# A change to a kernel

A Trainium2 kernel in raw Bass. Each change is traced through the code before it is run; then its result is given, and at the end why.

## The inputs

From the reference program:

~~~python
D_MODEL = 1024
BATCH = 1
SEQ = 256
DEPTH = 2
HEAD_DIM = 64
NA_HEADS = 8
DIFF_HEADS = 4
GQA_Q_HEADS = 8
GQA_KV_HEADS = 2
BRANCH_WIDTH = 512
N_BRANCHES = 3
D_FF = 2816
GRID_W = 64
NA_WIN_ROWS = 8
NA_WIN_COLS = 16
WINDOW = 128
BLOCK = 128
T5_BUCKETS = 32
T5_MAX_DIST = 128
T5_HEADS = DIFF_HEADS + GQA_Q_HEADS
NEG_INF = -1e30
EPS = 1e-6
PROJ_SPLITS = (
    NA_HEADS * HEAD_DIM, NA_HEADS * HEAD_DIM, NA_HEADS * HEAD_DIM,
    DIFF_HEADS * 2 * HEAD_DIM, DIFF_HEADS * 2 * HEAD_DIM, DIFF_HEADS * 2 * HEAD_DIM,
    GQA_Q_HEADS * HEAD_DIM, GQA_KV_HEADS * HEAD_DIM, GQA_KV_HEADS * HEAD_DIM,
)
W_IN_COLS = sum(PROJ_SPLITS)
PROJ_OFFSETS = tuple(sum(PROJ_SPLITS[:i + 1]) for i in range(len(PROJ_SPLITS) - 1))
CHUNK = 64
N_MEM = 256
N_A_LAYERS = DEPTH // 2
N_B_LAYERS = DEPTH - N_A_LAYERS
MAIN_WIDTH = 3 * D_MODEL // 4
MEM_WIDTH = D_MODEL // 4
MIX_WIDTH = MAIN_WIDTH + MEM_WIDTH
HG_HEAD_DIM = 128
HG_HEADS = MAIN_WIDTH // HG_HEAD_DIM
MEM_HEADS = 4
def setup_inputs(seed=0):
    out = dict(first_inputs(seed))
    for name, value in second_inputs(seed + 1).items():
        if name != "x":
            out[name + "_2"] = value
    return out
def setup_inputs(seed=0):
    import zlib
    import numpy as np
    out = dict(_drawn_inputs(seed))
    spreads = {}
    factors = {'b_gate': 8.0,
     'na_rpb': 3.627,
     'diff_subln_g': 3.693,
     'gqa_sink': 8.0,
     'ffn1_norm_2': 4.724,
     'mix_norm_2': 3.891,
     'mem_norm_2': 8.0,
     'mem_q_gain_2': 8.0,
     'mem_k_gain_2': 8.0,
     'hgrn_o_gain_2': 5.566,
     'fox_q_gain_2': 25.037,
     'kv_norm_2': 8.0,
     'fox_f_bias_2': 5.952,
     'fox_k_gain_2': 21.96,
     'ffn2_norm_2': 5.561}
    for name, (base, spread) in spreads.items():
        noise = np.random.default_rng([zlib.crc32(name.encode()), seed]).standard_normal(out[name].shape)
        drawn = base * np.exp(spread * noise) if base else spread * noise
        out[name] = __import__('jax').numpy.asarray(drawn.astype(out[name].dtype))
    for name, factor in factors.items():
        out[name] = (out[name] * factor).astype(out[name].dtype)
    return out
~~~

## The kernel

This version passes the check below. Parts that the changes do not touch are left out, as marked.

~~~python
import math
from contextlib import ExitStack
import numpy as np
import concourse.bass as bass
from concourse import mybir
F32 = mybir.dt.float32
F32R = mybir.dt.float32r
ALU = mybir.AluOpType
ACT = mybir.ActivationFunctionType
AX_X = mybir.AxisListType.X
P = 128
D_MODEL = 1024
SEQ = 256
DEPTH = 2
D_FF = 2816
KT = D_MODEL // P
FT = D_FF // P
# ... lines 18 to 27 left out
C_ID, C_BLK, C_PRE, C_ONE, C_NAM, C_SEG, C_LEFT, C_HM, C_CAUS, C_HOT, C_GM, C_END = np.cumsum(
# ... lines 29 to 63 left out
class Place:
    def __init__(self):
# ... lines 66 to 68 left out
        self.x = 0
        self.n = 0
        self.h = 0
        self.f = 0
# ... lines 73 to 78 stand in the diff
        self.link = 0
    def use(self, bank):
        self.fill[bank] += 1
        return self.fill[bank]
# ... lines 83 to 91 left out
def mixed_transformer(nc, A, C, out):
    def k_tiles(w):
        return w.rearrange("(k p) n -> p k n", p=P)
    ffn_w = [(A["ffn_w_gate"][l, j], A["ffn_w_up"][l, j], A["ffn_w_down"][l, j])
             for l in range(DEPTH) for j in range(2)]
    ffn_w += [(A[j + "_w_gate_2"][l], A[j + "_w_up_2"][l], A[j + "_w_down_2"][l])
              for l in range(DEPTH) for j in ("ffn1", "ffn2")]
    PLAN = [("start",)]
    for l in range(DEPTH):
# ... lines 101 to 105 left out
    PLAN += [("stats", "both"), ("normed",), ("ffn", 4, R_MIX),
             ("stats", "values"), ("normed",), ("hgrn",), ("out", 2, R_FFN2),
             ("stats",), ("normed",), ("ffn", 5, R_KV),
             ("stats", "values"), ("normed",), ("kv", R_FFN1 + KT), ("normed",), ("ffn", 6, R_MIX + KT),
             ("stats",), ("normed",), ("fox",), ("out", 3, R_FFN2 + KT),
# ... lines 111 to 137 left out
        before = [("sums", j - 1, 0)] if j else []
# ... lines 139 to 166 left out
    rpb_tab = nc.dram_tensor("rpb_tab", [DEPTH, 120, P], F32).ap()
    gate_tab = nc.dram_tensor("gate_tab", [12, SEQ], F32).ap()
    with ExitStack() as ctx:
        def sb(name, shape, dt=F32):
            return ctx.enter_context(nc.sbuf_tensor(name, shape, dt))
        def sem(name):
            return ctx.enter_context(nc.semaphore(name))
        ring_base = (nc.sbuf_base + 31) // 32 * 32
        sb("weights", [P, RING * SLOT + 8])
        raw = nc.alloc_sbuf_tensor_at("raw", [P, RING, SLOT], F32, offset=ring_base)
# ... lines 177 to 183 stand in the diff
        accT = sb("accT", [P, 2, 2, SEQ])
        cst = sb("cst", [P, C_SEG])
        rows = sb("rows", [P, 2, P])
        cols = sb("cols", [P, 2, P])
        epsc = sb("epsc", [P, 1])
        memk = sb("memk", [P, DEPTH, 2, SEQ])
        memv = sb("memv", [P, DEPTH, TT, 2 * P])
        negm = sb("negm", [P, 2, 2, TT])
        ssum = sb("ssum", [P, 2, 2, TT])
        esnk = sb("esnk", [P, 2, 2, TT])
        rinv = sb("rinv", [P, 2, 2, TT])
        lamp = sb("lamp", [P, DEPTH, 4, HD])
        lamw = sb("lamw", [P, DEPTH, 8])
        sinkc = sb("sinkc", [P, DEPTH, 8])
        lbc = sb("lbc", [P, 4, 6])
        ARENA = 88 * 1024 + 32
# ... lines 200 to 205 stand in the diff
        sb("arena", [P, ARENA // 4])
        base = (base + 31) // 32 * 32
        def at(name, off, shape, dt=F32):
            n = 4
            for s in shape[1:]:
                n *= s
            assert off + n <= ARENA - 32, (name, off + n)
            return nc.alloc_sbuf_tensor_at(name, shape, dt, offset=base + off)
        K = 1024
        natl = at("natl", 0, [P, 2, TT, D_MODEL])
        hot = at("hot", 16 * K, [P, 1024])
        t5s = at("t5s", 20 * K, [P, 512])
        rpbp = at("rpbp", 22 * K, [P, DEPTH, P])
        hm = at("hm", 24 * K, [P, DEPTH, KT, 2 * SEQ], F32R)
        gmr = at("gmr", 56 * K, [16, P])
# ... lines 221 to 232 stand in the diff
        kdup = at("kdup", 24 * K, [P, 2, SEQ])
        vnat = at("vnat", 26 * K, [P, TT, 9 * P])
        gates = at("gates", 35 * K, [P, 24, SEQ])
# ... lines 236 to 240 left out
        mrg = at("mrg", 59 * K, [P, KT, 2 * SEQ], F32R)
# ... lines 242 to 259 left out
        yh = at("yh", 56 * K, [P, KT, 2 * SEQ], F32R)
        Lh = at("Lh", 72 * K, [P, 2, 2, TT, SEQ])
        PTh = at("PTh", 80 * K, [P, 2, 2, TT, SEQ])
        fq = at("fq", 0, [P, 6, SEQ])
        fg = at("fg", 6 * K, [P, 6, SEQ])
        fqm = at("fqm", 12 * K, [P, 2, SEQ])
        yf = at("yf", 14 * K, [P, KT, 2 * SEQ], F32R)
# ... lines 267 to 273 left out
        hkv = at("hkv", 58 * K, [P, KT, 2 * SEQ], F32R)
        caus = at("caus", 82 * K, [P, TT, SEQ])
        ps = ctx.enter_context(nc.psum_tensor("ps", [P, 8, 512], F32))
        ident, blk, pre, one = (cst[:, c:c + P] for c in (C_ID, C_BLK, C_PRE, C_ONE))
# ... lines 278 to 284 left out
        summed = sem("summed")
# ... lines 286 to 294 left out
        act_hi, act_lo = sem("act_hi"), sem("act_lo")
        down_done = sem("down_done")
        filled = [sem(f"filled{i}") for i in range(8)]
        drained = [sem(f"drained{i}") for i in range(8)]
# ... lines 299 to 304 stand in the diff
        hl_hi, seg_ready = sem("hl_hi"), sem("seg_ready")
        hs_half, hn_rs, hn_mul, hg_mul = sem("hs_half"), sem("hn_rs"), sem("hn_mul"), sem("hg_mul")
        bias_in = [sem(f"bias_in{i}") for i in range(8)]
        bias_masked = sem("bias_masked")
# ... lines 309 to 412 left out
        def _(pool):
# ... lines 414 to 424 left out
            pool.dma_start(lamp[:, :, :, :], bass.AP(lam.tensor, 0, [[0, P], [4 * HD, DEPTH], [HD, 4], [1, HD]])).then_inc(vec_in, 16)
            pool.dma_start(sinkc[:, :, :], bass.AP(A["gqa_sink"].tensor, 0, [[0, P], [8, DEPTH], [1, 8]])).then_inc(vec_in, 16)
            for l in range(DEPTH):
                pool.dma_start(rpbp[0:120, l, 48:79], A["na_rpb"][l].rearrange("h r c -> (h r) c")).then_inc(small_in, 16)
            pool.wait_ge(small_in, 16 * DEPTH)
# ... lines 430 to 479 left out
        def _(pe):
            n = Place()
            mm = nc.tensor.matmul
            def fill(b):
                if n.fill[b]:
                    pe.wait_ge(drained[b], n.fill[b])
                n.use(b)
            stats_due = []
            def statistics():
# ... lines 489 to 492 left out
                if what == "both":
                    mm(ps[:, 4, 0:SEQ], one, sqw[:, 0, :], start=True, stop=True)
                    mm(ps[:, 4, SEQ:], one, sq[:, 0, :], start=True, stop=True).then_inc(filled[4], 1)
# ... lines 496 to 503 left out
            def acc_bank(e):
                if not isinstance(e, int) or e >= 2:
                    pe.wait_ge(summed, e - 1)
# ... lines 507 to 532 left out
            def token_slot(g, e, bank, src, hooks=None, waits=None, whole=True):
# ... lines 534 to 557 left out
            def narrow_duo(g, rhs, waits, first):
# ... lines 559 to 565 left out
                for k in range(first, KT):
# ... lines 567 to 569 left out
                narrow(range(4, KT), g + 1, 1, rhs).then_inc(slot_done, 1)
            def slot(g, gr, e, er, rhs, nts=(0, 1), hooks=None, waits=None):
                weights(g)
                acc_bank(e)
                for k in range(KT):
# ... lines 575 to 577 left out
                    if hooks and k in hooks:
                        hooks[k]()
# ... lines 580 to 582 left out
            def duo(g, e, rhs, waits, first, second=4, order=tuple(range(KT))):
# ... lines 584 to 602 left out
            def turn_rows(src, cols_):
                fill(6)
                for t in range(TT):
                    for i in range(cols_):
# ... lines 607 to 614 stand in the diff
            for kind, *arg in PLAN:
                if kind == "start":
                    def turn_in(i, j):
                        for k in (2 * j, 2 * j + 1):
# ... lines 619 to 634 left out
                    for k in range(KT):
# ... lines 636 to 642 left out
                    for k in range(KT):
                        low_in(0, k)
                        for nt in range(2):
                            last = lower(ps[:, nt, :], 0, k * SEQ + nt * P, hm[:, 0, k, :], k == KT - 1)
# ... lines 647 to 656 left out
                    def token_factors():
# ... lines 658 to 661 left out
                        mm(ps[:, 3, :], one, diag[:, :, :].rearrange("p a n -> p (a n)"), start=True, stop=True).then_inc(filled[3], 1)
                    def later_vectors():
# ... lines 664 to 669 left out
                        mm(ps[0:12, 5, :], relb[:, :], hot[0:32, 0:512], start=True, stop=True).then_inc(filled[5], 1)
                    token_slot(1, 1, 2, hm[:, 0], {5: turn_x}, low_in_1, whole=False)
                    n.h = 2
                    slot(2, 2, 2, 2, hm[:, 1], hooks={4: token_factors}, waits=h_in)
# ... lines 674 to 681 left out
                elif kind == "ffn":
                    duo(n.g, n.e, h, h_in, 6)
                    if n.f == 0:
                        pe.wait_ge(mk_sq, 1)
                        for l, b in enumerate((7, 5)):
                            fill(b)
                            mm(ps[:, b, :], blk, qm[:, l].rearrange("p a n -> p (a n)"), start=True, stop=True).then_inc(filled[b], 1)
# ... lines 689 to 704 left out
                    for s in range(FT // 2):
                        weights(n.g + s)
                        r = (n.g + s) % RING
                        if s == 0:
                            for m in range(2):
                                pe.wait_ge(summed, n.e - 1 + m)
# ... lines 711 to 840 left out
                elif kind == "out":
                    rhs, waits = (mrg, mrg, yh, yf)[arg[0]], h_in
                    if arg[0] == 2:
                        def waits(k):
                            if k >= 6:
                                pe.wait_ge(drained[MEM_VALUES], mem_fill[0])
                            else:
# ... lines 848 to 851 left out
                                pe.wait_ge(y_lo, DEPTH + k // 2 + 1)
                    if arg[0] == 3:
                        def tiles(s, ks):
                            for k in ks:
                                if k >= 6:
                                    pe.wait_ge(drained[2], av_fill[k - 6])
                                else:
                                    pe.wait_ge(y_lo, DEPTH + 3 + k + 1)
# ... lines 860 to 883 left out
                    elif arg[0] == 2:
# ... lines 885 to 906 left out
                        pe.wait_ge(summed, n.e)
# ... lines 908 to 916 left out
                elif kind == "hgrn":
                    e0 = n.e
                    turn_fill, cross_fill, sums_fill = {}, {}, {}
                    def head(what, hh, t):
# ... lines 921 to 963 left out
                        elif what == "sums":
                            pe.wait_ge(summed, e0 + 3 * (hh // 2) + 3)
# ... lines 966 to 976 left out
                        else:
# ... lines 978 to 982 left out
                            mm(ps[:, b, :], one, root[:, :, :].rearrange("p a n -> p (a n)"), start=True, stop=True).then_inc(filled[b], 1)
# ... lines 984 to 1029 left out
                    for s in range(2, 13):
                        if s == 2:
                            qk_norm()
                        hooks = {2 * p + 1: (lambda p=p: turn_at(s, p)) for p in range(3)}
# ... lines 1034 to 1054 left out
                elif kind == "fox":
                    q0 = n.q
                    turned_fill, av_fill = {}, {}
                    def scores(u):
# ... lines 1059 to 1061 left out
                        pe.wait_ge(qn_done, q0 + u // 2 + 1)
                        queries, keys = (fqm[:, j, :], memk[:, 1, j, :]) if what == "mem" else (fq[:, j, :], fk[:, j, :])
                        for c in range(2):
                            rows_ = slice(HD * c, HD * c + HD)
                            fill(4 + c)
                            mm(ps[:, 4 + c, 0:SEQ], queries[rows_, P:], keys[rows_, :], start=True, stop=True)
                            m = SEQ if what == "mem" else P
                            mm(ps[:, 4 + c, SEQ:SEQ + m], queries[rows_, 0:P], keys[rows_, 0:m], start=True, stop=True)\
# ... lines 1070 to 1081 left out
                    def values(u):
# ... lines 1083 to 1090 left out
                        for c in range(2):
# ... lines 1092 to 1094 left out
                            mm(o, v_[:, 0, col], pt[:, 0:SEQ], start=True, stop=False, skip_group_check=True)
                            m = 0 if what == "mem" else P
                            last = mm(o[:, m:], v_[:, 1, col], pt[:, SEQ:2 * SEQ - m], start=False, stop=True, skip_group_check=True)
                        last.then_inc(filled[2], 1)
                    u0 = n.u
                    narrow_duo(n.g, h, h_in, 6)
                    for s in range(2, 7):
                        i = 2 * (s - 3)
# ... lines 1103 to 1111 stand in the diff
                        def logits_and_values(u):
                            scores(u)
# ... lines 1114 to 1120 stand in the diff
                    n.g += 7
                    n.e += 7
                    n.u += 8
# ... lines 1124 to 1140 left out
        def _(act_e):
# ... lines 1142 to 1157 left out
            def mean_log():
                n.use(4)
                act_e.wait_ge(filled[4], n.fill[4])
                if stats_due and stats_due[0] == "both":
                    fn(rstd[:, 0:SEQ], ps[:, 4, 0:SEQ], ACT.Ln, bias=gain(1, R_EPS), scale=1.0 / D_MODEL)
                    fn(rstdf[:, :], ps[:, 4, SEQ:], ACT.Ln, bias=epsc[:, 0:1], scale=1.0 / D_MODEL).then_inc(drained[4], 1)
                else:
                    m = SEQ + 2 if stats_due and stats_due[0] == "values" else SEQ
                    fn(rstd[:, 0:m], ps[:, 4, 0:m], ACT.Ln, bias=epsc[:, 0:1], scale=1.0 / D_MODEL).then_inc(drained[4], 1)
# ... lines 1167 to 1173 left out
            def norm_pair(j, row, x=None, src=xT, dst=h):
                act_e.wait_ge(x_ready, (n.x if x is None else x) + j + 1)
# ... lines 1176 to 1178 left out
            def squares(j, x=None):
                act_e.wait_ge(x_ready, (n.x if x is None else x) + j + 1)
                fn(sq[:, 2 * j:2 * j + 2, :], xT[:, 2 * j:2 * j + 2, :], ACT.Square).then_inc(sq_ready, 1)
            def copy_out(g, c, e, er, only=None):
# ... lines 1183 to 1186 left out
                if only is not None:
# ... lines 1188 to 1203 left out
                for b in drains:
                    act_e.wait_ge(drained[b], n.fill[b])
                fn(dst, dst, ACT.Exp, scale=-0.5).then_inc(done, 1)
# ... lines 1207 to 1216 stand in the diff
                n.use(b)
                flat = dst[:, :, :].rearrange("p a n -> p (a n)")
                rsqrt(flat, [(flat, ps[:, b, :])], HD, [b], qn_rs)
# ... lines 1220 to 1229 left out
            for kind, *arg in PLAN:
                if kind == "start":
                    def token_sums(i, ts=range(TT)):
                        act_e.wait_ge(nat_in[i], 16)
                        for t in ts:
                            fn(junk[:, :], natl[:, i, t, :], ACT.Square, accum_out=ssq[:, 2 * i + t:2 * i + t + 1]).then_inc(ssq_done, 1)
                            act_e.wait_ge(ssq_done, 2 * i + t + 1)
                    def mem_pair(l, j):
# ... lines 1238 to 1240 left out
                        for i in range(2):
                            k = 2 * j + i
                            last = fn(hm[:, l, k, 0:SEQ], ps[:, 4 + j, i * SEQ:(i + 1) * SEQ], ACT.Copy,
                                      scale=gmem[:, KT * l + k:KT * l + k + 1])
# ... lines 1245 to 1267 left out
                    fn(ssq[:, :], ssq[:, :], ACT.Ln, bias=epsc[:, 0:1], scale=1.0 / D_MODEL).then_inc(ssq_done, 1)
# ... lines 1269 to 1288 left out
                    fn(qm[:, 1], memk[:, 1], ACT.Square).then_inc(mk_sq, 1)
# ... lines 1290 to 1304 left out
                elif kind == "ffn":
                    q0 = FT // 2 * n.f
# ... lines 1307 to 1310 left out
                    if q0:
                        act_e.wait_ge(act_lo, q0)
                    def pair(i, j):
# ... lines 1314 to 1317 left out
                        if not isinstance(i, int) or i or q0:
                            act_e.wait_ge(act_lo, q0 + i)
                        copy_out(g + 1, c + 1, e + 1, er + 1)
                        split(g + 2 + AHEAD, gr + 2 + AHEAD)
                        act_e.wait_ge(prod_ready, q0 + i + 1)
# ... lines 1323 to 1383 left out
                elif kind == "mix":
# ... lines 1385 to 1425 left out
                    for s in range(27):
# ... lines 1427 to 1442 left out
                        else:
                            if s == 26:
                                Lw = Lmix[:, 0].rearrange("p c a n -> p (c a n)")
                                fn(Lw, sq[:, 4:8, :].rearrange("p a n -> p (a n)"), ACT.Square).then_inc(ho_sq, 1)
# ... lines 1447 to 1502 left out
                elif kind == "hgrn":
                    def head(what, hh, t):
# ... lines 1505 to 1526 left out
                        elif what == "sums":
# ... lines 1528 to 1534 left out
                            fn(root[:, hh % 2, :], ps[:, b, P:3 * P], ACT.Square).then_inc(drained[b], 1)
# ... lines 1536 to 1568 left out
                    for s in range(13):
# ... lines 1570 to 1586 left out
                        if s and part != 1:
                            act_e.wait_ge(summed, n.e + s + 1)
# ... lines 1589 to 1598 left out
                        if s == 1:
# ... lines 1600 to 1606 left out
                            fn(qn[:, :, :], qn[:, :, :], ACT.Exp, scale=-0.5).then_inc(qn_rs, 1)
# ... lines 1608 to 1617 left out
                elif kind == "kv":
                    for s in range(7):
# ... lines 1620 to 1633 left out
                        elif s == 5:
                            qk_squares(fk[:, 4:6, :], (acc_free, n.e + 3), free=1)
# ... lines 1636 to 1640 left out
                elif kind == "fox":
# ... lines 1642 to 1681 left out
                        upper_out(i - 2)
                    for s in range(7):
                        if s == 0:
# ... lines 1685 to 1693 stand in the diff
                            for d, b in ((qn, 3), (sq[:, 6:8, :], 7)):
                                act_e.wait_ge(filled[b], n.use(b))
                                fn(d[:, :, :].rearrange("p a n -> p (a n)"), ps[:, b, :], ACT.Ln, bias=epsc[:, 0:1],
                                   scale=1.0 / HD).then_inc(drained[b], 1)
                            for d, b in ((qn, 3), (sq[:, 6:8, :], 7)):
# ... lines 1699 to 1705 stand in the diff
                                qk_roots((qn, sq[:, 6:8, :])[s - 3], 3)
                            if s == 4:
                                nc.scalar.preload_act_table_set("exp_and_others")
# ... lines 1709 to 1713 left out
                        if s == 3:
                            qk_squares(fq[:, 4:6, :], (summed, n.e + 4), sq[:, 6:8, :], 1)
                        if s >= 4:
                            act_e.wait_ge(summed, n.e + s + 1)
# ... lines 1718 to 1730 left out
        def _(dve):
            n = Place()
            v = nc.vector
            def link(ins):
                n.link += 1
                ins.then_inc(dve_link, 1)
                dve.wait_ge(dve_link, n.link)
            def split(g, gr):
# ... lines 1739 to 1741 left out
                v.tensor_tensor(wlo[:, gr % RING, :], raw[:, gr % RING, :], whi[:, gr % RING, :].bitcast(F32), ALU.subtract)\
# ... lines 1743 to 1745 left out
            def add_up(dst, c, e, er, cr=None, scaled=True, root=None):
                dve.wait_ge(acc_copied, c + 1)
                v.tensor_tensor(dst, acc(er), accT[:, (c if cr is None else cr) % 2], ALU.add).then_inc(summed, 1)
                dve.wait_ge(summed, e + 1)
                if not scaled:
                    return
                if root is None:
                    dve.wait_ge(rstd_ready, n.n)
                v.tensor_tensor(dst, dst, rstd2 if root is None else root, ALU.mult).then_inc(acc_free, 1)
            def token_taken(c, e):
                dve.wait_ge(acc_copied, c + 1)
                dve.wait_ge(summed, e)
                v.memset(tick[:, 0:1], 0.0).then_inc(summed, 1)
                dve.wait_ge(acc_free, e)
                v.memset(tick[:, 1:2], 0.0).then_inc(acc_free, 1)
            rstd2 = bass.AP(rstd[:, :].tensor, rstd[:, :].offset, [rstd[:, :].ap[0], [0, 2], [1, SEQ]])
            def norm_pair(j, row, src=xT, dst=h):
                dve.wait_ge(h_hi, 4 * n.h + j + 1)
                for k in (2 * j, 2 * j + 1):
                    last = v.scalar_tensor_tensor(dst[:, k, SEQ:], src[:, k, :], gain(0, row + k), dst[:, k, 0:SEQ].bitcast(F32),
                                                  ALU.mult, ALU.subtract)
                last.then_inc(h_lo, 1)
            def sum_squares(j, weighted=False):
                n.squares += 1
                dve.wait_ge(sq_ready, n.squares)
                if weighted:
                    for i in range(2):
# ... lines 1773 to 1775 left out
                        else:
                            ins = v.scalar_tensor_tensor(sqw[:, i, :], sq[:, k, :], gain(1, R_BOTH + k), sqw[:, i, :], ALU.mult, ALU.add)
                    link(ins)
                    if j == 3:
                        v.tensor_tensor(sqw[:, 0, :], sqw[:, 0, :], sqw[:, 1, :], ALU.add)
                if j:
# ... lines 1782 to 1787 stand in the diff
                dve.wait_ge(qn_rs, n.q)
                v.scalar_tensor_tensor(dst, dst, g_col, src[:, :, :], ALU.mult, ALU.mult).then_inc(qn_done, 1)
            def toeplitz(r, a):
                t = biasr[:, r, :]
                return bass.AP(t.tensor, t.offset + 3 * P - 1 - a * P, [t.ap[0], [-1, SEQ]])
            n.bias, n.masked, n.bias_in, n.y_hi, n.squares, n.exps = 0, 0, [0] * 8, 0, 0, 0
            def small_vectors():
                lam4 = lamp[:, :, :, :].rearrange("p l (a b) n -> p l a b n", b=2)
                for l in range(DEPTH):
                    link(v.tensor_tensor(lam4[:, l, :, 0, :], lam4[:, l, :, 0, :], lam4[:, l, :, 1, :], ALU.mult))
                    link(v.tensor_reduce(lamw[:, l, 0:2], lam4[:, l, :, 0, :], AX_X, ALU.add))
                    lam_init = 0.8 - 0.6 * math.exp(-0.3 * l)
                    link(v.tensor_scalar(gain(1, R_SUB + l), gain(1, R_SUB + l), 1.0 - lam_init, None, ALU.mult))
                link(v.tensor_scalar(sinkc[:, :, :], sinkc[:, :, :], -1.0, None, ALU.mult))
                halves = cols[:, 1, R_BG:R_BG + 48]
                link(v.tensor_scalar(halves, halves, 0.5, None, ALU.mult))
                both = cols[:, 1, R_BOTH:R_BOTH + KT]
                g_last = cols[:, 0, R_FINAL:R_FINAL + KT]
                g_ffn = cols[:, 0, R_FFN1:R_FFN1 + KT]
                link(v.tensor_tensor(both, g_last, g_last, ALU.mult))
                link(v.tensor_scalar(both, both, EPS, None, ALU.add))
                link(v.tensor_tensor(g_ffn, g_ffn, g_last, ALU.mult))
                link(v.memset(cols[:, 1, R_EPS:R_EPS + 1], EPS * EPS))
                lb = cols[:, 1, R_LB:R_LB + 6]
                v.tensor_tensor(lbc[:, 0, :], lb, lb, ALU.subtract).then_inc(lb_ready, 1)
                dve.wait_ge(mk_rs, 1)
                for l in range(DEPTH):
                    v.scalar_tensor_tensor(memk[:, l], memk[:, l], gain(1, R_MK + l), qm[:, l], ALU.mult, ALU.mult)
                dve.wait_ge(small_exp, 1)
                link(v.reciprocal(lbc[:, 2, :], lbc[:, 1, :]))
                link(v.tensor_tensor(lbc[:, 1, :], lbc[:, 1, :], lbc[:, 2, :], ALU.mult))
                link(v.tensor_tensor(lbc[:, 2, :], lbc[:, 1, :], lbc[:, 1, :], ALU.subtract))
                link(v.tensor_scalar(lbc[:, 3, :], lbc[:, 2, :], -1.0, 1.0, ALU.mult, ALU.add))
                for l in range(DEPTH):
                    lam_init = 0.8 - 0.6 * math.exp(-0.3 * l)
                    link(v.tensor_tensor(lamw[:, l, 4:5], lamw[:, l, 3:4], lamw[:, l, 2:3], ALU.subtract))
                    link(v.tensor_scalar(lamw[:, l, 4:5], lamw[:, l, 4:5], -lam_init, None, ALU.add))
            for kind, *arg in PLAN:
                if kind == "start":
                    def mem_pair(l, j):
                        dve.wait_ge(h_hi, 4 * l + j + 1)
                        for i in range(2):
                            k = 2 * j + i
                            last = v.scalar_tensor_tensor(hm[:, l, k, SEQ:], ps[:, 4 + j, i * SEQ:(i + 1) * SEQ],
                                                          gmem[:, KT * l + k:KT * l + k + 1],
                                                          hm[:, l, k, 0:SEQ].bitcast(F32), ALU.mult, ALU.subtract)
# ... lines 1834 to 1860 left out
                    v.tensor_tensor(memk[:, 0], acc(0), accT[:, 0], ALU.add).then_inc(summed, 1)
# ... lines 1862 to 1871 left out
                    dve.wait_ge(summed, 1)
                    v.memset(tick[:, 0:1], 0.0).then_inc(summed, 1)
# ... lines 1874 to 1881 left out
                    dve.wait_ge(summed, 1)
# ... lines 1883 to 1917 left out
                elif kind == "ffn":
                    q0 = FT // 2 * n.f
# ... lines 1920 to 1922 left out
                    def pair(i, j):
# ... lines 1924 to 1926 left out
                        dve.wait_ge(silu_done, q0 + i + 1)
                        v.tensor_tensor(b1, b0, b1, ALU.mult).then_inc(prod_ready, 1)
                        split(g + 2 + AHEAD, gr + 2 + AHEAD)
                        dve.wait_ge(act_hi, q0 + i + 1)
                        a_t = act[:, bass.ds(2 * i, 2), :]
                        v.tensor_tensor(a_t[:, :, SEQ:], b1, a_t[:, :, 0:SEQ].bitcast(F32), ALU.subtract).then_inc(act_lo, 1)
# ... lines 1933 to 1941 left out
                    if arg[0] == 6:
                        dve.wait_ge(fz_log, 3)
                        v.tensor_tensor_scan(fz[:, 0, :], fz[:, 2, :], fz[:, 1, :], 0.0, ALU.add, ALU.subtract).then_inc(fl_ready, 1)
# ... lines 1945 to 1948 left out
                    def gate_rows(heads):
                        for hh in heads:
                            ins = v.scalar_tensor_tensor(fb[:, 0, hh, :], fb[:, 1, hh, :], fdn[:, 1, hh:hh + 1], caus[:, 0, :],
# ... lines 1952 to 1960 left out
                    for s in range(FT // 2):
# ... lines 1962 to 1980 left out
                        if arg[0] == 4 and 1 <= s <= 4:
                            dve.wait_ge(final_rstd, 1)
                            for k in (2 * s - 2, 2 * s - 1):
                                ins = v.scalar_tensor_tensor(xT[:, k, :], xT[:, k, :], gain(0, R_FINAL + k), rstdf[:, :],
# ... lines 1985 to 2008 left out
                elif kind == "mix":
                    l = arg[0]
                    turned_last = {}
                    def reduce(b):
                        for i in range(2):
                            kind, j, _ = BATCHES[b][i]
                            for c in range(2):
# ... lines 2016 to 2035 left out
                                if kind == "gqa":
# ... lines 2037 to 2040 left out
                                    v.tensor_scalar(esnk[:, i, c, :], m, sink, None, ALU.subtract).then_inc(l_ready, 1)
                    def scale(b):
                        for i in range(2):
# ... lines 2044 to 2055 left out
                            if kind == "diff":
                                link(ins)
                                for a in range(TT):
                                    ins = v.scalar_tensor_tensor(Lmix[:, i, 0, a, :], Lmix[:, i, 1, a, :], r[:, 1, a:a + 1],
# ... lines 2060 to 2067 left out
                    for s in range(27):
# ... lines 2069 to 2096 left out
                        elif s == 14:
# ... lines 2098 to 2104 left out
                            v.tensor_tensor(sq[:, 0, :], ps[:, b + 1, 0:SEQ], accT[:, c % 2, 1, :], ALU.add).then_inc(summed, 1)
                            dve.wait_ge(summed, e + 1)
                            v.tensor_tensor(kdup[:, :, :], kdup[:, :, :], rstd2, ALU.mult)
                            v.tensor_tensor(sq[:, 0, :], sq[:, 0, :], rstd[:, 0:SEQ], ALU.mult).then_inc(acc_free, 1)
                        else:
                            if s == 26:
                                dve.wait_ge(ho_sq, 2 * l + 2)
                                v.tensor_tensor(sub_lo[:, :], Lmix[:, 0].rearrange("p c a n -> p (c a n)"), sub_hi[:, :].bitcast(F32),
                                                ALU.subtract).then_inc(ho_lo, 1)
# ... lines 2114 to 2119 left out
                elif kind == "branch":
                    Lw = Lmix[:, 0].rearrange("p c a n -> p (c a n)")
                    d4 = sq[:, 4:8, :].rearrange("p a n -> p (a n)")
                    for s in range(6):
# ... lines 2124 to 2141 left out
                        v.scalar_tensor_tensor(gt, gt, 1.0, ps[:, b:b + 2, :].rearrange("p b (a n) -> p (b a) n", a=2),
                                               ALU.add, ALU.mult).then_inc(summed, 1)
                        dve.wait_ge(acc_free, n.e + s)
                        v.memset(ssum[:, 0, 0, :], 0.0).then_inc(acc_free, 1)
                        if s >= 2:
                            dve.wait_ge(summed, n.e + s + 1)
# ... lines 2148 to 2150 left out
                            else:
                                for m in (0, 2):
                                    v.tensor_tensor(gt[:, m:m + 2], g0_[:, m:m + 2], gt[:, m:m + 2], ALU.add).then_inc(merged, 1)
                                for m in (0, 2):
                                    dve.wait_ge(h_hi, 4 * n.h + 2 * (s - 4) + m // 2 + 1)
                                    hi = mrg[:, j + m:j + m + 2, 0:SEQ].bitcast(F32)
                                    v.scalar_tensor_tensor(mrg[:, j + m:j + m + 2, SEQ:], gt[:, m:m + 2], 0.5, hi,
                                                           ALU.mult, ALU.subtract).then_inc(h_lo, 1)
# ... lines 2159 to 2161 left out
                elif kind == "out":
# ... lines 2163 to 2171 left out
                    def residual(s):
# ... lines 2173 to 2180 left out
                        dve.wait_ge(summed, e)
                        v.memset(ssum[:, 0, 0, :], 0.0).then_inc(summed, 1)
# ... lines 2183 to 2190 left out
                    for s in range(4):
                        e = n.e + s
                        x2 = xT[:, 2 * s:2 * s + 2, :]
                        if arg[0] == 3:
# ... lines 2195 to 2197 left out
                            if s:
                                dve.wait_ge(summed, e)
                            v.memset(ssum[:, 0, 0, :], 0.0).then_inc(summed, 1)
# ... lines 2201 to 2208 left out
                    if arg[0] == 3:
                        dve.wait_ge(summed, n.e + 4)
# ... lines 2211 to 2214 left out
                elif kind == "hgrn":
                    def head(what, hh, t):
# ... lines 2217 to 2222 left out
                        elif what == "decay":
# ... lines 2224 to 2229 left out
                            for lv in range(4 * t, 4 * t + 4):
# ... lines 2231 to 2236 left out
                                ins = v.tensor_tensor(d, d, kq, ALU.mult)
# ... lines 2238 to 2272 left out
                    def mem(what, u):
# ... lines 2274 to 2296 left out
                        elif what == "values":
# ... lines 2298 to 2301 left out
                            v.tensor_tensor(yb[:, :, SEQ:], ps[:, MEM_VALUES, :].rearrange("p (a n) -> p a n", a=2),
                                            yb[:, :, 0:SEQ].bitcast(F32), ALU.subtract).then_inc(drained[MEM_VALUES], 1)
# ... lines 2304 to 2329 left out
                    for s in range(13):
# ... lines 2331 to 2354 left out
                        if s and part == 1:
# ... lines 2356 to 2358 left out
                            last.then_inc(summed, 1)
                        elif part >= 2 and s:
                            v.scalar_tensor_tensor(dst, src, 0.5, rstd2, ALU.mult, ALU.mult).then_inc(summed, 1)
                        else:
                            v.tensor_tensor(dst, src, rstd2, ALU.mult).then_inc(summed, 1)
# ... lines 2364 to 2369 left out
                        if part == 2 and s:
                            dve.wait_ge(z_post, n.post)
                            q_ = hq[:, 2 * hp:2 * hp + 2, :]
                            link(v.scalar_tensor_tensor(q_, q_, 1.0, t, ALU.add, ALU.mult))
# ... lines 2374 to 2377 left out
                        if s and part == 0:
                            dve.wait_ge(z_post, n.post)
                            for i in range(2):
                                hh = 2 * hp + i
                                link(v.tensor_scalar(t[:, i, :], t[:, i, :], lbc[:, 3, hh:hh + 1], lbc[:, 2, hh:hh + 1],
# ... lines 2383 to 2385 left out
                        if s == 1:
                            qk_norm(hqm[:, :, :], gain(1, R_MQ))
# ... lines 2388 to 2400 left out
                    n.g += 13
                    n.e += 13
                    n.u += 2
# ... lines 2404 to 2409 stand in the diff
                        if s < 3:
                            add_up(fk[:, 2 * s:2 * s + 2, :], c, e, e)
                        elif s < 6:
                            token_taken(c, e)
                        else:
                            dve.wait_ge(acc_copied, c + 1)
                            v.tensor_tensor(fz[:, 0, :], ps[:, 2 * (e % 2) + 1, 0:SEQ], accT[:, c % 2, 1, :], ALU.add).then_inc(summed, 1)
                            dve.wait_ge(summed, e + 1)
# ... lines 2418 to 2421 left out
                            link(v.tensor_scalar(fz[:, 2, :], fz[:, 0, :], 0.0, None, ALU.min))
# ... lines 2423 to 2427 left out
                elif kind == "fox":
                    p0 = n.post
                    turned_fill = {}
                    def logits(u):
# ... lines 2432 to 2434 left out
                        for c in range(2):
# ... lines 2436 to 2441 left out
                            if what == "mem":
                                m = negm[:, u % 2, c, :]
                                link(v.tensor_reduce(m, ps[:, b, :].rearrange("p (a n) -> p a n", a=TT), AX_X, ALU.max, negate=True))
# ... lines 2445 to 2452 left out
                    def scaled(u):
# ... lines 2454 to 2462 left out
                        link(v.reciprocal(r, ssum[:, u % 2]))
# ... lines 2464 to 2479 left out
                    def lower_part(u):
# ... lines 2481 to 2487 left out
                        v.tensor_tensor(yt[:, SEQ:], src, yt[:, 0:SEQ].bitcast(F32), ALU.subtract)\
# ... lines 2489 to 2492 left out
                    def step(i, g=None):
# ... lines 2494 to 2496 left out
                        if i in (4, 6):
                            gates_of(i // 2 - 2)
                        if g is not None:
# ... lines 2500 to 2505 stand in the diff
                        if s == 2:
                            qk_norm(fqm[:, :, :], gain(1, R_MQ + 1), qn, 3)
                            qk_norm(fq[:, 0:2, :], gain(1, R_FQ), sq[:, 6:8, :])
                        if s >= 3:
                            step(2 * s - 6, n.g + s + 1)
                            step(2 * s - 5, n.g + 8 if s == 6 else None)
                            if s < 5:
                                qk_norm(fq[:, 2 * s - 4:2 * s - 2, :], gain(1, R_FQ), (qn, sq[:, 6:8, :])[s - 3], 3)
                            if s == 4:
                                lower_part(1)
                        dst = fqm[:, :, :] if s == 0 else fq[:, 2 * s - 2:2 * s, :] if s < 4 else accT[:, s % 2]
                        src = ps[:, 2 * s:2 * s + 2, 0:SEQ] if s < 2 else ps[:, s % 2, :].rearrange("p (a n) -> p a n", a=2)
# ... lines 2518 to 2523 stand in the diff
                    n.g += 7
                    n.e += 7
                    n.u += 8
# ... lines 2527 to 2534 left out
def kernel(**inputs):
# ... lines 2536 to 2548 left out
    out = nc.dram_tensor("out", [1, SEQ, D_MODEL], F32, kind="ExternalOutput").ap()
# ... lines 2550 to 2552 left out
~~~

## The check

Each version is built for the chip and then run in the instruction-level simulator with its race detector on. The run must end, and the outputs must be finite and agree with the reference within bounds. A version can fail by a data race, a semaphore race, a deadlock, NaN or inf, wrong values, a read of memory that it has not written, or a refusal by the build. The simulator fills memory that was never written with NaN and refuses most reads of bytes that still belong to an earlier tile.

## Change 1, to the kernel above

~~~diff
--- before.py
+++ after.py
@@ -73,6 +73,7 @@
         self.s = 0
         self.u = 0
         self.q = 0
+        self.low = 0
         self.post = 0
         self.fill = [0] * 8
         self.o = 0
@@ -177,7 +178,10 @@
         wlo = nc.alloc_sbuf_tensor_at("wlo", [P, RING, SLOT], F32R, offset=ring_base)
         whi = sb("whi", [P, RING, SLOT], F32R)
         xT = sb("xT", [P, KT, SEQ])
-        sq = sb("sq", [P, KT, SEQ])
+        sq_base = (nc.sbuf_base + 31) // 32 * 32
+        sb("squares", [P, KT * SEQ + 8])
+        sq = nc.alloc_sbuf_tensor_at("sq", [P, KT, SEQ], F32, offset=sq_base)
+        sq_r = nc.alloc_sbuf_tensor_at("sq_r", [P, KT, SEQ], F32R, offset=sq_base)
         h = sb("h", [P, KT, 2 * SEQ], F32R)
         rstd = sb("rstd", [P, SEQ + 2])
         tick = sb("tick", [P, 2])
@@ -200,6 +204,7 @@
         qn_base = (nc.sbuf_base + 31) // 32 * 32
         sb("pair", [P, 2 * SEQ + 8])
         qn = nc.alloc_sbuf_tensor_at("qn", [P, 2, SEQ], F32, offset=qn_base)
+        qn_r = nc.alloc_sbuf_tensor_at("qn_r", [P, 2, SEQ], F32R, offset=qn_base)
         hll = nc.alloc_sbuf_tensor_at("hll", [P, 2, TT, P], F32R, offset=qn_base)
         relb = sb("relb", [32, 12])
         base = nc.sbuf_base
@@ -221,12 +226,15 @@
         gmem = at("gmem", 57 * K, [P, 16])
         qm = at("qm", 64 * K, [P, DEPTH, 2, SEQ])
         junk = at("junk", 68 * K, [P, D_MODEL])
+        qm_r = at("qm_r", 64 * K, [P, DEPTH, 2, SEQ], F32R)
+        junk_r = at("junk_r", 68 * K, [P, D_MODEL], F32R)
         diag = at("diag", 72 * K, [P, 4, P])
         rstdm = at("rstdm", 74 * K, [P, SEQ])
         ssq = at("ssq", 87 * K, [P, 4])
         sqw = at("sqw", 56 * K, [P, 2, SEQ])
         rstdf = at("rstdf", 58 * K, [P, SEQ])
         onat = at("onat", 0, [P, TT, D_MODEL])
+        blk_r = at("blk_r", 87 * K + 512, [P, P], F32R)
         act = at("act", 0, [P, FT, 2 * SEQ], F32R)
         qk = at("qk", 0, [P, 12, 2, SEQ])
         ymix = at("ymix", 0, [P, 12, 2 * SEQ], F32R)
@@ -299,6 +307,7 @@
         l_ready, p_exp, p_ready = sem("l_ready"), sem("p_exp"), sem("p_ready")
         y_hi, y_lo, mix_lo = sem("y_hi"), sem("y_lo"), sem("mix_lo")
         qn_sq, qn_rs, qn_done = sem("qn_sq"), sem("qn_rs"), sem("qn_done")
+        qn_low, mk_low = sem("qn_low"), sem("mk_low")
         f_gate, lf_done = sem("f_gate"), sem("lf_done")
         hx_ready, hs_ready = sem("hx_ready"), sem("hs_ready")
         ho_sq, ho_lo, ho_rs, ho_n = sem("ho_sq"), sem("ho_lo"), sem("ho_rs"), sem("ho_n")
@@ -607,8 +616,17 @@
                         last = nc.tensor.transpose(ps[:, 6, (t * cols_ + i) * P:(t * cols_ + i + 1) * P],
                                                    src[:, i, t * P:(t + 1) * P], ident)
                 last.then_inc(filled[6], 1)
-            def qk_norm(src=qn, b=7):
+            def two_parts(b, high, low):
+                fill(b)
+                mm(ps[:, b, :], blk_r[:, :], high, start=True, stop=False)
+                mm(ps[:, b, :], blk_r[:, :], low, start=False, stop=True).then_inc(filled[b], 1)
+            def qk_norm(src=qn, b=7, low=None):
                 n.q += 1
+                if low is not None:
+                    n.low += 1
+                    pe.wait_ge(qn_low, n.low)
+                    two_parts(b, src[:, :, :].rearrange("p a n -> p (a n)"), low.rearrange("p a n -> p (a n)"))
+                    return
                 pe.wait_ge(qn_sq, n.q)
                 fill(b)
                 mm(ps[:, b, :], blk, src[:, :, :].rearrange("p a n -> p (a n)"), start=True, stop=True).then_inc(filled[b], 1)
@@ -1103,9 +1121,9 @@
                         def norm_of(s_):
                             if s_ == 2:
                                 pe.wait_ge(summed, n.e + 2)
-                                qk_norm(qn, 3)
+                                qk_norm(qn_r, 3, low=sq_r[:, 2:4, :])
                             elif s_ in (3, 4):
-                                qk_norm(qn if s_ == 3 else sq[:, 6:8, :], 3)
+                                qk_norm(qn_r if s_ == 3 else sq[:, 6:8, :], 3, low=sq_r[:, 2:4, :] if s_ == 3 else None)
                         def third():
                             turned(i - 1)
                             norm_of(s)
@@ -1114,7 +1132,7 @@
                             values(u - 2)
                         hooks = {1: lambda: logits_and_values(i), 3: third, 5: lambda: logits_and_values(i + 1)}
                         if s == 2:
-                            hooks = {2: third, 3: lambda: qk_norm(sq[:, 6:8, :])}
+                            hooks = {2: third, 3: lambda: qk_norm(sq_r[:, 6:8, :], low=sq_r[:, 4:6, :])}
                         narrow_slot(n.g + s, n.e + s, s, h, hooks)
                         if s > 2:
                             turned(i)
@@ -1207,10 +1225,12 @@
             def qk_norm(src, ready):
                 qk_squares(src, ready)
                 qk_roots()
-            def qk_squares(src, ready, dst=qn, free=0):
+            def qk_squares(src, ready, dst=qn, free=0, full=None):
                 act_e.wait_ge(*ready)
                 if n.q - free:
                     act_e.wait_ge(qn_done, n.q - free)
+                if full is not None:
+                    fn(full, src, ACT.Square)
                 fn(dst[:, :, :], src, ACT.Square).then_inc(qn_sq, 1)
                 n.q += 1
             def qk_roots(dst=qn, b=7):
@@ -1685,9 +1705,9 @@
                             split(n.g + 2, n.g + 2)
                             mean_log()
                             mean_root()
-                            qk_squares(fqm[:, :, :], (summed, n.e + 1), free=1)
+                            qk_squares(fqm[:, :, :], (summed, n.e + 1), qn_r, 1)
                         elif s == 1:
-                            qk_squares(fq[:, 0:2, :], (summed, n.e + 2), sq[:, 6:8, :], 1)
+                            qk_squares(fq[:, 0:2, :], (summed, n.e + 2), sq_r[:, 6:8, :], 1)
                             split(n.g + 3, n.g + 3)
                         elif s == 2:
                             load_roots()
@@ -1699,7 +1719,7 @@
                                 act_e.wait_ge(drained[b], n.fill[b])
                                 fn(d[:, :, :], d[:, :, :], ACT.Exp, scale=-0.5).then_inc(qn_rs, 1)
                             split(n.g + 4, n.g + 4)
-                            qk_squares(fq[:, 2:4, :], (summed, n.e + 3), free=1)
+                            qk_squares(fq[:, 2:4, :], (summed, n.e + 3), qn_r, 1)
                         else:
                             step(2 * s - 6)
                             if s < 5:
@@ -1782,6 +1802,9 @@
                     link(v.tensor_tensor(sq[:, 0:2, :], sq[:, 0:2, :], sq[:, 2 * j:2 * j + 2, :], ALU.add))
                 if j == 3:
                     v.tensor_tensor(sq[:, 0, :], sq[:, 0, :], sq[:, 1, :], ALU.add).then_inc(sum_done, 1)
+            def low_part(low, full, high, squares):
+                dve.wait_ge(qn_sq, squares)
+                v.tensor_tensor(low, full, high, ALU.subtract).then_inc(qn_low, 1)
             def qk_norm(dst, g_col, src=qn, b=7):
                 n.q += 1
                 n.use(b)
@@ -2404,6 +2427,8 @@
                 elif kind == "kv":
                     for s in range(7):
                         split(n.g + s + AHEAD, n.g + s + AHEAD)
+                        if s == 0:
+                            v.tensor_copy(blk_r[:, :], blk)
                         if s == 4:
                             qk_norm(fk[:, 0:2, :], gain(1, R_FK))
                         c, e = n.c + s, n.e + s
@@ -2500,6 +2525,7 @@
                             split(g, g)
                         gated(i - 2)
                         scaled(i)
+                    q0 = n.q
                     for s in range(7):
                         if s == 0:
                             split(n.g + 2, n.g + 2)
@@ -2518,6 +2544,12 @@
                         dve.wait_ge(slot_done, n.g + s + 1)
                         dve.wait_ge(rstd_ready, n.n)
                         v.tensor_tensor(dst, src, rstd2, ALU.mult).then_inc(summed, 1)
+                        if s < 3:
+                            k, high = (4, sq[:, 6:8, :]) if s == 1 else (2, qn[:, :, :])
+                            full = sq[:, k:k + 2, :]
+                            dve.wait_ge(summed, n.e + s + 1)
+                            link(v.tensor_tensor(full, dst, dst, ALU.mult))
+                            low_part(sq_r[:, k:k + 2, :], full, high, q0 + s + 1)
                         if s == 1:
                             split(n.g + 3, n.g + 3)
                     n.post += 3
~~~

### Trace

1. The diff, in order.
 - `Place` gains `low`.
 - `sq` becomes a view at `sq_base` over a padded "squares" reservation, with the F32R twin `sq_r`. `qn` gains `qn_r`.
 - The arena gains `qm_r`, `junk_r` and `blk_r` (87K+512, 512 bytes per partition).
 - New semaphores are `qn_low` and `mk_low`.
 - PE gains `two_parts` and a `low` argument of `qk_norm`. Fox norms 1, 2 and 3 use it on banks 3, 7 and 3; norm 4 stays fp32.
 - ACT writes the squares of norms 1 to 3 through `qn_r` and `sq_r[:, 6:8]`, and `qk_squares` gets an unused `full`.
 - DVE gains `low_part`, a copy to `blk_r` at kv s == 0, `q0 = n.q`, and for s < 3 a square plus a subtraction in `sq[2:4]` or `sq[4:6]`.

2. Allocation. "squares" reserves KT*SEQ + 8 floats, so 32 spare bytes cover rounding the base up to a multiple of 32. `sq` and `sq_r` take 8192 bytes from that base and stay inside. Growth is 32 bytes. The total cannot be formed, since RING and SLOT are left out.

3. Does `blk_r` fit the arena? Its end is 87K + 512 + 512 = 88K. The assertion allows up to ARENA - 32 = 88K, so equality passes. `ssq` takes 16 bytes at 87K and does not meet it.

4. Who else owns bytes 87.5K to 88K? `PTh` starts at 80K and has 2*2*2*256 floats, 8K, so it covers them. `PTh` belongs to the hgrn phase. The copy is issued in "kv", after hgrn, out 2, and ffn 5. By then DVE has waited on `summed`, `sq_ready` and `h_hi` chains that follow out 2, whose PE reads of `yh` depend on the memory values. `caus` ends at 84K, `act` at 44K, `hkv` at 74K. The tensors of lines 267 to 273 are left out, so their extent is not checkable.

5. Is `blk_r` ready for PE? `v.tensor_copy(blk_r[:, :], blk)` carries no increment. PE first reads it after `pe.wait_ge(qn_low, 1)`, raised by a DVE instruction more than a phase later. The Trainium skill's VectorE page says that a following op starts only when the pipe has emptied, but warns that this is no data fence for the next instruction. Here many linked and waited DVE instructions lie between copy and increment, all of ffn 6 included. The shape is [128, 128] on both sides and values are kept.

6. Counts of `qn_sq`. PE takes `q0 = n.q` at the fox start and waits `qn_done` at `q0 + u // 2 + 1`, so the earlier norms are counted before fox. DVE takes its own before the s loop, and the printed loop start shows no leftover kv norm. ACT raises `qn_sq` to q0+1, q0+2, q0+3 at s = 0, 1, 2. DVE waits `q0 + s + 1`. They agree.

7. Trip s = 0. DVE writes fqm with `then_inc(summed, 1)`, reaching n.e+1, then waits that value, so its own read of `dst` is fenced. `link` fences `full`. ACT waits (summed, n.e+1) and qn_done q0-1, writes `qn_r`, raises `qn_sq`. DVE subtracts and raises `qn_low` to 1. ACT needs nothing from DVE past `summed`, so no cycle. Output `sq_r[:, 2:4]` is exactly in place over `full`; each element is read at the position written, the form `wlo` already has over `raw`.

8. Old contents of `sq[2:6]`. ACT's statistics squares were awaited by DVE (`sq_ready`) and read by DVE in `sum_squares`. PE reads only `sq[:, 0, :]` here. So the DVE write follows every printed user. Whether left-out ACT fox lines use `sq[2:6]` cannot be seen.

9. Trip s = 1. `full` is `sq[4:6]`, high is `sq[6:8]`, ACT waits (summed, n.e+2), and `qn_low` reaches 2. Only afterwards does DVE run `split(n.g + 3, ...)`. Could this delay close a loop? ACT issues the squares before its own split n.g+3, and PE slot 2 uses weights n.g+2, split at s = 0. No loop.

10. Trip s = 2 on PE. Hook 2 keeps `pe.wait_ge(summed, n.e + 2)`, which protects bank 3 from the slot 1 result. It waits `qn_low` 1, fills bank 3, and multiplies high then low with start True, then False on the same region. `filled[3]` rises once, matching ACT's one `n.use(3)`. Hook 3 waits `qn_low` 2 and does bank 7 with `sq_r[6:8]` and `sq_r[4:6]`. The right lows pair with the right highs.

11. The removed `qn_sq` wait. PE used it to order ACT's square before its read. Now `low_part` waits `qn_sq` before the subtraction that raises `qn_low`, so the order is transitive.

12. ACT's Ln writes `qn` and `sq[6:8]` after `filled[3]` and `filled[7]`. DVE's reads of the highs preceded `qn_low` and thus those fills. Covered.

13. Reuse of `sq[2:4]` at s = 2 is the sharpest hazard: may DVE overwrite the low of norm 1 while PE reads it? At the top of s == 2 DVE runs `qk_norm(fqm...)`, which waits `qn_rs`, raised by ACT only after `filled[3]`, PE's completion. That wait closes it. DVE then waits slot_done n.g+3, writes, and waits qn_sq q0+3. ACT at s = 2 does its roots, `split(n.g + 4, ...)`, then waits summed n.e+3 and qn_done q0+1. DVE gave both already. ACT's split needs the load and an old slot; DVE's own split n.g+4 comes at s = 3 and PE slot 3 uses n.g+3. No cycle in the printed lines.

14. Trip s = 3. PE waits `qn_low` 3 in `third`, DVE having finished it after slot 2. ACT at s == 3 writes `sq[6:8]` as fp32 with qn_done q0+2; PE's norm 4 at s_ == 4 passes low None and waits qn_sq q0+4. `n.q` rises also in the low branch, so this value is right.

15. Dtypes. `blk_r`, `qn_r`, `sq_r` are all F32R and each is last written through an F32R output before the F32R matmul. Both matmul operands have the same dtype, 512 columns fill one bank. Highs read as F32 by DVE are the same bytes. `qm_r`, `junk_r`, `mk_low` are never used.

16. Values. low = dst*dst - high, so high + low gives the square up to a tiny rounding, whatever ACT's Square rounds to. The square that gives `full` reads dst before DVE normalises it. Sums over a block of 64 scaled by 1/HD are as before.

17. No fault found. The riskiest new access is DVE's rewrite of `sq[:, 2:4]` at s = 2 against PE's read, closed by `dve.wait_ge(qn_rs, n.q)`. What remains is unseen users of `sq[2:6]` or of the arena's last 512 bytes, and the space total. The forecast is a pass.

Verdict before the run: it passes the check (chance of passing: 83 in 100).

### Result

The version read memory that it had not written, or went out of bounds.

~~~text
RuntimeError: Attempt to read data for sbuf tensor qn_53 (id: 33) accessed memory that's potentially conflicting with
  - qn_r_54 (line 207, 
~~~

## Trying a fix

The message, cut after "(line 207, ", refuses a read through `qn_53` (id 33) of bytes that conflict with `qn_r_54`; line 207 is the `qn_r` allocation. At fox s == 0 ACT writes the rounded squares through `qn_r` and raises `qn_sq`. DVE waits for that count, then `low_part` reads `high`, which the change set to `qn[:, :, :]`: the same address, but the other tensor, with no write through `qn` in between. At s == 1 the same line pairs an ACT write through `sq_r[:, 6:8, :]` with a read through `sq[:, 6:8, :]`. A repair has to read through the writing tensor, viewed as F32, as `split` does with `whi`. Changing ACT's outputs instead would lose the F32R operands that PE multiplies. Later `Ln` writes through `qn` and `sq` precede the root reads.

~~~diff
--- before.py
+++ after.py
@@ -2546,5 +2546,5 @@
                         v.tensor_tensor(dst, src, rstd2, ALU.mult).then_inc(summed, 1)
                         if s < 3:
-                            k, high = (4, sq[:, 6:8, :]) if s == 1 else (2, qn[:, :, :])
+                            k, high = (4, sq_r[:, 6:8, :].bitcast(F32)) if s == 1 else (2, qn_r[:, :, :].bitcast(F32))
                             full = sq[:, k:k + 2, :]
                             dve.wait_ge(summed, n.e + s + 1)
~~~

Both high parts are now read through the tensor that ACT wrote, with unchanged addresses, shapes and F32 arithmetic. `full` is still written and read through `sq`, and the low part is written and read through `sq_r`. No count and no space changes. The run stopped at the first such read, so a later fault may have been hidden: a left-out user of `sq[:, 2:6]` or of the bytes under `blk_r`. A pass is more likely than not. Chance of passing: 80 in 100.

The patched version passed the check.

The run confirms that the three high reads pass when they go through `qn_r` and `sq_r`. It was not a chip run. No run tested the `sq_r[:, 6:8, :]` half alone. Address, bytes, order and arithmetic are the same as before, so the patch only quiets the check. It gives up no overlap and no part of the change. The `bitcast` could also stand inside `low_part`, with the two `_r` views passed as `high`.

## Why change 1 failed

The simulator ties bytes to the tensor that last wrote them and refuses most reads through another tensor that lies on them, even at an equal address. The rule rests on the message and on the check's wording about bytes that still belong to an earlier tile. Before the change, ACT's squares had one name for writer and reader: `qk_squares(fqm[:, :, :], (summed, n.e + 1), free=1)` wrote `qn` by default, and PE's norm read `qn`.

The code shows one address and a semaphore wait before the read, so only the checker objects to this access.

The trace in hindsight. Step 15 went wrong: "Highs read as F32 by DVE are the same bytes." That is true of the bytes, but it assumed that the simulator follows addresses only. The test was to set the name of each write beside the name of each read. The other new reads do match: `full` is written and read as `sq`, the low parts are written and read as `sq_r`, `dst` and `blk_r` are read under the names they were written by, PE reads the highs under ACT's names, and ACT's Ln rewrites `qn` and `sq[:, 6:8]` before Exp reads them.

The printed code held the hint: `split` reads the high weights as `whi[:, gr % RING, :].bitcast(F32)`, under the writer's name. Step 7 likened the new subtraction to that one for its output and passed over the input's name; step 11 traced only its order. Step 17's "No fault found" was therefore wrong, and its list of what remained was incomplete: the refused read stands in the printed code. The risk that it ranked highest was not the one that failed.

To carry over. When a change adds a second tensor name over the same SBUF bytes, list for every read the name of the last write before it; where an F32R write is to be read as F32, read through the writer's name with `bitcast`, since this simulator refuses most reads through the other alias even at an equal address.
